# Head of the kernel: first four weight chunks staged in fp32 and cast on chip, AdaLN casts and matmuls split and reordered, last contraction step of the first four z chunks split by column half

A Trainium2 kernel in raw Bass for eight cores, reviewed for correctness before it was run.

## The reference

~~~python
import jax, jax.numpy as jnp
from jax import lax
import numpy as np
D_MODEL = 1024
BATCH = 32
SEQ = 2048
DEPTH = 1
CHUNK = 64
EXPAND = 2
E_TOTAL = EXPAND * D_MODEL
E_POOL = E_TOTAL // 2
E_CONV = E_TOTAL // 2
POOL_WINDOWS = (2, 4, 8, 16)
N_POOL_GROUPS = len(POOL_WINDOWS)
POOL_GROUP = E_POOL // N_POOL_GROUPS
CONV_K = 3
N_BRANCHES = 2
RMS_EPS = 1e-6
IN_SPLITS = (E_POOL, E_POOL,
             E_CONV, E_CONV, E_CONV, E_CONV,
             D_MODEL, D_MODEL)
IN_WIDTH = sum(IN_SPLITS)
kernel_name = "hybrid_pool_shortconv_gated_merge_adaln"
def rmsnorm(x, g):
    xf = x.astype(jnp.float32)
    r = lax.rsqrt(jnp.mean(xf * xf, axis=-1, keepdims=True) + RMS_EPS)
    return (xf * r).astype(x.dtype) * g
def split_cols(z):
    idx = np.cumsum(IN_SPLITS)[:-1].tolist()
    return jnp.split(z, idx, axis=-1)
def multiscale_pool_residual(u, pool_w):
    b, s, _ = u.shape
    uf = u.astype(jnp.float32)
    cs = jnp.pad(jnp.cumsum(uf, axis=1), ((0, 0), (1, 0), (0, 0)))
    pos = jnp.arange(1, s + 1, dtype=jnp.float32)
    groups = []
    for gi, w in enumerate(POOL_WINDOWS):
        sl = slice(gi * POOL_GROUP, (gi + 1) * POOL_GROUP)
        c_g = cs[:, :, sl]
        lagged = jnp.pad(c_g, ((0, 0), (w, 0), (0, 0)))[:, : s + 1]
        wsum = c_g[:, 1:] - lagged[:, 1:]
        cnt = jnp.minimum(pos, float(w))[None, :, None]
        groups.append(wsum / cnt - uf[:, :, sl])
    pooled = jnp.stack(groups, axis=2)
    mixed = jnp.einsum("bsgi,gio->bsgo", pooled, pool_w.astype(jnp.float32))
    return mixed.reshape(b, s, E_POOL).astype(u.dtype)
def causal_depthwise_conv(v, k, bias):
    s = v.shape[1]
    vp = jnp.pad(v, ((0, 0), (CONV_K - 1, 0), (0, 0)))
    out = bias
    for j in range(CONV_K):
        out = out + vp[:, j:j + s] * k[j]
    return out
def setup_inputs(seed: int = 0) -> dict:
    key = jax.random.key(seed)
    ks = jax.random.split(key, 16)
    f32 = jnp.float32
    nrm = lambda k, shape, sc: jax.random.normal(k, shape, f32) * sc
    return {
        "x": nrm(ks[0], (BATCH, SEQ, D_MODEL), 1.0),
        "c": nrm(ks[1], (BATCH, D_MODEL), 1.0),
        "ada_w": nrm(ks[2], (DEPTH, D_MODEL, 3 * D_MODEL), 0.2 * D_MODEL ** -0.5),
        "ada_b": nrm(ks[3], (DEPTH, 3 * D_MODEL), 0.02),
        "norm_g": 1.0 + nrm(ks[4], (DEPTH, D_MODEL), 0.05),
        "w_in": nrm(ks[5], (DEPTH, D_MODEL, IN_WIDTH), D_MODEL ** -0.5),
        "b_in": nrm(ks[6], (DEPTH, IN_WIDTH), 0.02),
        "pool_w": nrm(ks[7], (DEPTH, N_POOL_GROUPS, POOL_GROUP, POOL_GROUP), POOL_GROUP ** -0.5),
        "pool_scale": 1.0 + nrm(ks[8], (DEPTH, E_POOL), 0.1),
        "conv_w": nrm(ks[9], (DEPTH, CONV_K, E_CONV), CONV_K ** -0.5),
        "conv_b": nrm(ks[10], (DEPTH, E_CONV), 0.02),
        "w_out_a": nrm(ks[11], (DEPTH, E_POOL, D_MODEL), E_POOL ** -0.5),
        "w_out_b": nrm(ks[12], (DEPTH, E_CONV, D_MODEL), E_CONV ** -0.5),
        "w_o": nrm(ks[13], (DEPTH, D_MODEL, D_MODEL), D_MODEL ** -0.5),
        "final_g": 1.0 + nrm(ks[14], (D_MODEL,), 0.05),
    }
def reference(x, c, ada_w, ada_b, norm_g, w_in, b_in, pool_w, pool_scale,
              conv_w, conv_b, w_out_a, w_out_b, w_o, final_g):
    c_act = jax.nn.silu(c)
    for l in range(DEPTH):
        mod = c_act @ ada_w[l] + ada_b[l]
        shift, scale, gate = jnp.split(mod, 3, axis=-1)
        h = rmsnorm(x, norm_g[l]) * (1.0 + scale[:, None, :]) + shift[:, None, :]
        z = h @ w_in[l] + b_in[l]
        a_v, a_g, b_B, b_C, b_v, b_g, m_a, m_b = split_cols(z)
        y_a = multiscale_pool_residual(a_v, pool_w[l]) * pool_scale[l] * jax.nn.silu(a_g)
        o_a = y_a @ w_out_a[l]
        y_b = b_B * causal_depthwise_conv(b_C * b_v, conv_w[l], conv_b[l]) * jax.nn.silu(b_g)
        o_b = y_b @ w_out_b[l]
        merged = jax.nn.sigmoid(m_a) * o_a + jax.nn.sigmoid(m_b) * o_b
        x = x + gate[:, None, :] * (merged @ w_o[l])
    return rmsnorm(x, final_g)
~~~

## The kernel before

This version passed the check below.

Parts that the change does not touch are left out, as marked.

~~~python
import numpy as np
from contextlib import ExitStack
import concourse.bass as bass
import concourse.mybir as mybir
from concourse.bass_utils import run_bass_kernel_spmd
F32 = mybir.dt.float32
BF16 = mybir.dt.bfloat16
I32 = mybir.dt.int32
AF = mybir.ActivationFunctionType
ALU = mybir.AluOpType
D = 1024
SEQ = 2048
NCORES = 8
TP = 1024
NWS = 72
NSLOT = 8
EPS = 1e-6
WINDOWS = (2, 4, 8, 16)
class Buf:
    __slots__ = ("name", "w", "r")
    def __init__(self, name):
        self.name = name
        self.w = None
        self.r = {}
class Prog:
    ENGS = ("pe", "act", "dve", "pool", "sp")
    def __init__(self, nc, stack):
# ... lines 28 to 33 left out
        for e in ("pe", "act", "dve", "pool"):
            self.esem[e] = stack.enter_context(nc.semaphore("s_" + e))
        self.dsem = {}
        self.dcnt = {}
    def _waits(self, eng, reads, writes):
        need = {}
        def add(tok):
            if tok is None:
                return
            s, v = tok
            if eng == "pe" and s == ("e", "pe"):
                return
            if need.get(s, 0) < v:
                need[s] = v
        for b in reads:
            add(b.w)
        for b in writes:
            add(b.w)
            for t in b.r.items():
                add(t)
        out = []
        kn = self.known[eng]
# ... lines 56 to 75 left out
    def dma(self, eng, semname, fn, reads=(), writes=()):
        if semname not in self.dsem:
            self.dsem[semname] = self.stack.enter_context(self.nc.semaphore("d_" + semname))
# ... lines 79 to 81 left out
        s = ("d", semname)
        if prev > 0 and self.known[eng].get(s, 0) < prev:
            self.known[eng][s] = prev
            waits.append((s, prev))
# ... lines 86 to 90 left out
    def final_wait(self, eng):
        waits = [(("d", n), v) for n, v in self.dcnt.items() if v > 0]
        self.q[eng].append((None, waits, None, 0))
    def _sem(self, s):
        kind, name = s
        return self.esem[name] if kind == "e" else self.dsem[name]
    def emit(self):
        nc = self.nc
        with nc.Block() as block:
            def run(engname):
                def body(e):
                    for fn, waits, s, inc in self.q[engname]:
                        for (ws, wv) in waits:
                            e.wait_ge(self._sem(ws), wv)
                        if fn is None:
                            continue
                        ins = fn(e)
                        ins.then_inc(self._sem(s), inc)
                return body
            block.tensor(run("pe"))
            block.scalar(run("act"))
            block.vector(run("dve"))
            block.gpsimd(run("pool"))
            block.sync(run("sp"))
def build_nc(nseq):
    NT = nseq * SEQ
    NPASS = NT // TP
    nc = bass.Bass("TRN2", target_bir_lowering=False)
    dt_in = lambda n, sh: nc.dram_tensor(n, sh, F32, kind="ExternalInput").ap()
    x_d = dt_in("x", [NT, D])
    xt_d = dt_in("xT", [8, 128, NT])
    cT_d = dt_in("cT", [128, 8 * nseq])
    ws_d = dt_in("ws", [NWS, 128, 1024])
    wvt_d = dt_in("wvt", [128, 8192])
    adaw_d = dt_in("adaw", [8, 2, 128, 1024])
# ... lines 126 to 130 left out
    y_d = nc.dram_tensor("y", [NT, D], F32, kind="ExternalOutput").ap()
    wb_d = nc.dram_tensor("wb", [NWS + 8, 128, 1024], BF16, kind="Internal").ap()
    rs_d = nc.dram_tensor("rs", [NPASS, 1024], F32, kind="Internal").ap()
    gd_d = nc.dram_tensor("gd", [nseq, 1024], BF16, kind="Internal").ap()
    with ExitStack() as st:
        P = Prog(nc, st)
        sbt = lambda n, sh, dt: st.enter_context(nc.sbuf_tensor("sb_" + n, sh, dt))
        pst = lambda n, sh, dt: st.enter_context(nc.psum_tensor("ps_" + n, sh, dt))
        bufs = lambda n, k: [Buf("%s%d" % (n, i)) for i in range(k)]
        hT = [sbt("hT%d" % i, [128, 8, TP], BF16) for i in range(2)]
        ya = sbt("ya", [128, 8, TP], BF16)
        yb = sbt("yb", [128, 8, TP], BF16)
        mg = sbt("mg", [128, 8, TP], BF16)
        wsl = [sbt("wsl%d" % i, [128, 8, 128], BF16) for i in range(NSLOT)]
        wo = sbt("wo", [128, 8, 1024], BF16)
        gbc = sbt("gbc", [128, 1024], BF16)
# ... lines 147 to 150 left out
        scb = sbt("scb", [128, 8, nseq], BF16)
        mod = sbt("mod", [128, 8, nseq], F32)
        Asc = sbt("Asc", [128, 8, nseq], F32)
        ab1 = sbt("ab1", [128, 8], F32)
        bvb = sbt("bvb", [128, 8], BF16)
# ... lines 156 to 159 left out
        XT = [sbt("xt%d" % i, [128, 1024], F32) for i in range(2)]
        XF = [sbt("xf%d" % i, [128, 1024], F32) for i in range(2)]
        rb = sbt("rb", [128, 1024], F32)
        XNB = [rb[:, i * 512:(i + 1) * 512].bitcast(BF16) for i in range(2)]
        junk = sbt("junk", [128, 1024], BF16)
        NXN = 4
        XN = [sbt("xn%d" % i, [128, 1024], F32) for i in range(NXN)]
        stat = sbt("stat", [128, 3, 8], F32)
        nwt = sbt("nwt", [128, 32], F32)
        T1 = [sbt("t1_%d" % i, [128, TP], F32) for i in range(2)]
        T2 = [sbt("t2_%d" % i, [128, TP], F32) for i in range(2)]
        T3 = [sbt("t3_%d" % i, [128, TP], F32) for i in range(2)]
        V = [sbt("v_%d" % i, [128, TP + 2], F32) for i in range(2)]
        U = [sbt("u_%d" % i, [128, TP + 16], F32) for i in range(2)]
        SA = sbt("sa", [128, TP + 16], F32)
        SB = sbt("sb", [128, TP + 16], F32)
        pw = fgbc[:].bitcast(BF16).rearrange("p (g k n) -> p g k n", g=4, k=2)
        Vh = sbt("vh", [128, 8, 2], F32)
        Uh = sbt("uh", [128, 8, 16], F32)
        tfix = sbt("tfix", [128, 16], F32)
        NZ = 4
        Z = [pst("z%d" % i, [128, 1024], F32) for i in range(NZ)]
        bZ = bufs("z", NZ)
        bhT = [bufs("hT0_", 8), bufs("hT1_", 8)]
        braw = bufs("raw", 8)
        bya = bufs("ya", 8)
        byb = bufs("yb", 8)
        bmg = bufs("mg", 8)
        bws = bufs("ws", NSLOT)
        bwb = bufs("wb", NWS + 8)
        bwv = bufs("wv", 8)
        brs = bufs("rs", NPASS)
        bgd = Buf("gd")
        bada = bufs("ada", 16)
        badz = Buf("adz")
        bhalf = Buf("zhalf")
        bstg = bufs("stg", 12)
        bss = bufs("ss", 8)
        brr = bufs("rr", 8)
        bwvt = bufs("wvt", 4)
        badg = bufs("adg", 4)
        bconst = Buf("const")
        bident = Buf("ident")
        bcT = Buf("cT")
        bscb = Buf("scb")
        bab1 = Buf("ab1")
        bfg = Buf("fg")
        bcv = Buf("cvec")
        bbf = Buf("bfold")
        bbv = Buf("bvb")
        bpw = Buf("pw")
        bwo = bufs("wo", 8)
        bmod = bufs("mod", 8)
        bgbc = Buf("gbc")
        bXT = bufs("xt", 2)
        bXF = bufs("xf", 2)
        brb = Buf("rb")
        bXNB = bufs("xnb", 2)
        bjunk = Buf("junk")
        bXN = bufs("xn", NXN)
        bst = bufs("stat", 3)
        bnwp = bufs("nwp", 2)
        bnwt = bufs("nwt", 2)
        bT1 = bufs("t1_", 2)
        bT2 = bufs("t2_", 2)
        bT3 = bufs("t3_", 2)
        bV = bufs("v", 2)
        bU = bufs("u", 2)
        bSA = Buf("sa")
        bSB = Buf("sb")
        bVh = bufs("vh", 8)
        bUh = bufs("uh", 8)
        btfix = Buf("tfix")
        def c_bin(zc):
            return cvec[:, 32 + zc:33 + zc]
# ... lines 235 to 259 left out
        def weights_in(p):
            out = [w for s in steps(p) for w in weights_of(s)]
            for j in range(8):
                if p == 0 and j == 0:
                    out += [("z", 56), ("b", 0), ("z", 48), ("a", 0)]
                else:
                    out += [("a", j), ("z", 48 + j), ("b", j), ("z", 56 + j)]
            return out
        order = [w for w in weights_in(0) if w[0] != "f"]
        place = {w: n for n, w in enumerate(order)}
        for c in range(8):
            place[("f", c)] = NWS + c
        stream = [(p, w) for p in range(NPASS) for w in weights_in(p) if p > 0 or w[0] != "f"]
        branch = [w for w in order if w[0] == "z" and w[1] < 48]
        late = set(branch[0:16] + [w for w in order if w not in branch and w[1] % 2 == 1])
        def from_input(n):
            p, w = stream[n]
            return p == 0 or (p == 1 and w in late)
        def keeps(n):
            p, w = stream[n]
            return (p == 1) if w in late else (p == 0)
        extras = []
        def issue_w(n, behind=()):
            if n >= len(stream):
                return
            slot = n % NSLOT
            at = place[stream[n][1]]
            dst = wsl[slot]
            if from_input(n):
                P.dma("pool", "w%d" % slot,
                      lambda e: e.dma_start(out=dst[:].rearrange("p k n -> p (k n)"), in_=ws_d[at]),
                      reads=list(behind), writes=[bws[slot]])
            else:
                P.dma("sp", "v%d" % slot,
                      lambda e: e.dma_start(out=dst[:].rearrange("p k n -> p (k n)"), in_=wb_d[at]),
                      reads=[bwb[at]], writes=[bws[slot]])
            if extras:
                extras.pop(0)()
        def keep_w(n):
            if not keeps(n):
                return
            slot = n % NSLOT
            at = place[stream[n][1]]
            P.dma("act", "k%d" % slot,
                  lambda e: e.dma_start(out=wb_d[at], in_=wsl[slot][:].rearrange("p k n -> p (k n)")),
                  reads=[bws[slot]], writes=[bwb[at]])
        later = []
        def after(steps_on, fn):
            later.append([steps_on, fn])
        def tick():
            due = [f for f in later if f[0] <= 1]
            rest = [f for f in later if f[0] > 1]
            later[:] = rest
            for f in rest:
                f[0] -= 1
            for f in due:
                f[1]()
        stage = [(XT[0], bXT[0]), (XT[1], bXT[1]), (T1[0], bT1[0]), (T1[1], bT1[1]),
                 (T2[0], bT2[0]), (T2[1], bT2[1]), (T3[0], bT3[0]), (T3[1], bT3[1])]
        adat = [(ya if m < 4 else yb)[:].rearrange("p k n -> p (k n)")[:, (m % 4) * 2048:(m % 4 + 1) * 2048]
                .rearrange("p (s k n) -> p s k n", s=2, k=8) for m in range(8)]
        half16 = lambda t, i: t[:, 2 * i:2 * i + 2, :].bitcast(F32).rearrange("p k n -> p (k n)")
        astage = [(half16(mg, i), bstg[i]) for i in range(4)] + [(half16(wo, i), bstg[4 + i]) for i in range(4)]
        astage += [(half16(hT[1], i), bstg[8 + i]) for i in range(4)] + [(XN[i][:], bXN[i]) for i in range(4)]
        zrot = {"n": 0}
        wpos = {"n": 0}
        tcnt = {"n": 0}
        def next_z():
            i = zrot["n"] % NZ
            zrot["n"] += 1
            return i
        def next_t():
            ti = tcnt["n"] % 2
            tcnt["n"] += 1
            return ti
        def take_w(p, expect):
            n = wpos["n"]
            assert stream[n] == (p, expect), (stream[n], p, expect)
            keep_w(n)
            wpos["n"] += 1
            return n
        def mm_chunk(e, zb, w, src):
            ins = None
            for k in range(8):
                for sblk in range(2):
                    ins = e.matmul(Z[zb][:, sblk * 512:(sblk + 1) * 512], w[:, k, :],
                                   src[:, k, sblk * 512:(sblk + 1) * 512], start=(k == 0), stop=(k == 7))
            return ins
        def z_mm(p, zc):
            own = p == 0 and zc < 8
            zb = next_z()
            hb = p % 2
            if own:
                w = hT[1][:, zc, :].rearrange("p (k n) -> p k n", k=8)
                P.op("pe", lambda e: mm_chunk(e, zb, w, hT[hb]), reads=[bwv[zc - zc % 2], bwv[zc - zc % 2 + 1]] + bhT[hb],
                     writes=[bZ[zb]])
                return zb
            n = take_w(p, ("f" if zc < 8 else "z", zc))
            slot = n % NSLOT
            P.op("pe", lambda e: mm_chunk(e, zb, wsl[slot], hT[hb]), reads=[bws[slot]] + bhT[hb], writes=[bZ[zb]])
            issue_w(n + NSLOT)
            return zb
        def o_mm(p, kind, j, ysb, bysb):
            n = take_w(p, (kind, j))
            slot = n % NSLOT
            zb = next_z()
            P.op("pe", lambda e: mm_chunk(e, zb, wsl[slot], ysb), reads=[bws[slot]] + bysb, writes=[bZ[zb]])
            issue_w(n + NSLOT)
            return zb
        def rstd(ss, out, breads, bout):
            P.op("dve", lambda e: e.tensor_scalar(out=ss, in0=ss, scalar1=1.0 / D, scalar2=EPS,
                                                  op0=ALU.mult, op1=ALU.add), reads=breads, writes=breads)
            k = ss.shape[1]
            P.op("pool", lambda e: e.tensor_tensor(out=out, in0=ss, in1=mhalf[:, 0:k], op=ALU.pow),
                 reads=breads + [bconst], writes=[bout])
        def head():
            P.dma("act", "s0", lambda e: e.dma_start(out=cvec[:], in_=cv_d), writes=[bcv])
            P.dma("act", "s1", lambda e: e.dma_start(out=cT[:], in_=cT_d), writes=[bcT])
            for t in range(8):
                buf, bb = stage[t]
                P.dma("sp", "xs%d" % t,
                      lambda e, buf=buf, t=t: e.dma_start(out=buf[:], in_=x_d[t * 128:(t + 1) * 128, :]),
                      writes=[bb])
            P.op("pool", lambda e: e.memset(mhalf[:], -0.5), writes=[bconst])
            P.op("pool", lambda e: e.memset(ident[:], 0.0), writes=[bident])
            P.op("pool", lambda e: e.affine_select(out=ident[:], in_=ident[:], pattern=[[-1, 128]],
                                                   compare_op=ALU.not_equal, fill=1.0, base=0, channel_multiplier=1),
                 reads=[bident], writes=[bident])
            P.op("pool", lambda e: e.iota(invi[:], pattern=[[1, 16]], base=1, channel_multiplier=0),
                 writes=[btfix])
            for n in range(4):
                issue_w(n)
            for h in range(16):
                P.dma("sp", "ah%d" % h,
                      lambda e, h=h: e.dma_start(out=astage[h][0], in_=adaw_d[h // 2][h % 2]), writes=[astage[h][1]])
            P.op("dve", lambda e: e.tensor_copy(out=invc[:], in_=invi[:]), reads=[btfix], writes=[bconst])
            P.op("dve", lambda e: e.reciprocal(out=invc[:], in_=invc[:]), reads=[bconst], writes=[bconst])
            P.op("dve", lambda e: e.tensor_scalar(out=ab1[:], in0=cvec[:, 8:16], scalar1=1.0, scalar2=None,
                                                  op0=ALU.add), reads=[bcv], writes=[bab1])
            P.op("dve", lambda e: e.tensor_copy(out=bvb[:], in_=cvec[:, 32:40]), reads=[bcv], writes=[bbv])
            def square(t):
                buf, bb = stage[t]
                P.op("act", lambda e: e.activation(out=junk[:], in_=buf[:], func=AF.Square, accum_out=stat[:, 0, t:t + 1]),
                     reads=[bb], writes=[bjunk, bss[t]])
            def rms(t):
                rstd(stat[:, 0, t:t + 1], stat[:, 1, t:t + 1], [bss[t]], brr[t])
            def norm(t):
                buf, bb = stage[t]
                xnb = XNB[t % 2]
                P.op("dve", lambda e: e.tensor_scalar(out=xnb, in0=buf[:], scalar1=stat[:, 1, t:t + 1],
                                                      scalar2=None, op0=ALU.mult),
                     reads=[bb, brr[t], bss[t], bst[0], bst[1]], writes=[bXNB[t % 2]])
            def turn(t):
                xnb = XNB[t % 2]
                zb = next_z()
                PT = Z[zb][:, 0:512].bitcast(BF16).rearrange("p (f t) -> p f t", t=128)
                def tr(e):
                    ins = None
                    for fc in range(8):
                        ins = e.transpose(PT[:, fc, :], xnb[:, fc * 128:(fc + 1) * 128], ident[:])
                    return ins
                P.op("pe", tr, reads=[bXNB[t % 2], bident], writes=[bZ[zb]])
                return zb, PT
            def evac(t, zb, PT):
                P.op("dve", lambda e: e.tensor_copy(out=hT[0][:, :, t * 128:(t + 1) * 128], in_=PT),
                     reads=[bZ[zb]], writes=[braw[t]])
            for t in range(8):
                square(t)
                if t == 4:
                    P.op("act", lambda e: e.activation(out=scb[:].rearrange("p k b -> p (k b)"), in_=cT[:], func=AF.Silu),
                         reads=[bcT], writes=[bscb])
            turned = []
            rms(0)
            for t in range(8):
                if t + 1 < 8:
                    rms(t + 1)
                norm(t)
                turned.append(turn(t))
                if t > 0:
                    evac(t - 1, *turned[t - 1])
            evac(7, *turned[7])
        def cast_ada(m):
            for s in (1, 0):
                src, bsrc = astage[2 * m + s]
                dst = adat[m][:, s, :, :].rearrange("p k n -> p (k n)")
                if s == 1:
                    P.op("act", lambda e, src=src, dst=dst: e.activation(out=dst, in_=src, func=AF.Copy), reads=[bsrc],
                         writes=[bada[2 * m + s]])
                else:
                    P.op("dve", lambda e, src=src, dst=dst: e.tensor_copy(out=dst, in_=src), reads=[bsrc],
                         writes=[bada[2 * m + s]])
        def head_z():
            ns = [take_w(0, w) for w in (("z", 24), ("z", 32), ("z", 40), ("z", 16))]
            zbs = [next_z() for _ in ns]
            za = zbs[3]
            def ada(m):
                cast_ada(m)
                ps = Z[za][:, 512:512 + 2 * nseq].rearrange("p (s b) -> p s b", s=2)
                def mm(e):
                    ins = None
                    for s in range(2):
                        for k in range(8):
                            ins = e.matmul(ps[:, s, :], adat[m][:, s, k, :], scb[:, k, :],
                                           start=(k == 0), stop=(k == 7))
                    return ins
                P.op("pe", mm, reads=[bada[2 * m], bada[2 * m + 1], bscb], writes=[badz] + ([bZ[za]] if m == 0 else []))
                P.op("dve", lambda e: e.tensor_scalar(out=mod[:, m, :], in0=ps[:, 0, :], scalar1=cvec[:, m:m + 1],
                                                      scalar2=None, op0=ALU.add),
                     reads=[badz, bcv], writes=[bmod[m]])
                P.op("dve", lambda e: e.tensor_scalar(out=Asc[:, m, :], in0=ps[:, 1, :], scalar1=ab1[:, m:m + 1],
                                                      scalar2=cvec[:, 24 + m:25 + m], op0=ALU.add, op1=ALU.mult),
                     reads=[badz, bcv, bab1], writes=[bmod[m]])
                P.op("dve", lambda e: e.tensor_scalar(out=hT[0][:, m, :], in0=hT[0][:, m, :],
                                                      scalar1=Asc[:, m, 0:1], scalar2=mod[:, m, 0:1],
                                                      op0=ALU.mult, op1=ALU.add),
                     reads=[bmod[m]] + braw, writes=[bhT[0][m]])
            def part(e, m, c, sblk):
                return e.matmul(Z[zbs[c]][:, sblk * 512:(sblk + 1) * 512], wsl[ns[c] % NSLOT][:, m, :],
                                hT[0][:, m, sblk * 512:(sblk + 1) * 512], start=(m == 0), stop=(m == 7))
            def run(pairs):
                def mm(e):
                    ins = None
                    for m, c, sblk in pairs:
                        ins = part(e, m, c, sblk)
                    return ins
                return mm
            bw4 = [bws[n % NSLOT] for n in ns]
            def zk(m):
                if m < 7:
                    P.op("pe", run([(m, c, s) for c in range(4) for s in range(2) if (c, s) != (3, 1)]),
                         reads=bw4 + [bhT[0][m]], writes=[bZ[zb] for zb in zbs[0:3]] + [bhalf])
                    return
                for c in range(3):
                    P.op("pe", run([(7, c, 0), (7, c, 1)]), reads=[bw4[c], bhT[0][7]], writes=[bZ[zbs[c]]])
                P.op("pe", run([(7, 3, 0)]), reads=[bw4[3], bhT[0][7]], writes=[bhalf])
                P.op("pe", run([(k, 3, 1) for k in range(8)]), reads=[bw4[3]] + bhT[0], writes=[badz, bhalf, bZ[za]])
            ada(0)
            for m in range(8):
                if m + 1 < 8:
                    ada(m + 1)
                zk(m)
            extras.append(lambda: P.dma(
                "pool", "spw", lambda e: e.dma_start(out=pw.rearrange("p g k n -> p (g k n)"), in_=pw_d),
                writes=[bpw]))
            for g in (3, 2, 1, 0):
                extras.append(lambda g=g: P.dma(
                    "pool", "swv%d" % g,
                    lambda e: e.dma_start(out=mg[:, 2 * g:2 * g + 2, :].rearrange("p k n -> p (k n)"),
                                          in_=wvt_d[:, g * 2048:(g + 1) * 2048]), writes=[bwvt[g], bstg[g]]))
            for q in range(4):
                extras.append(lambda q=q: P.dma(
                    "pool", "sag%d" % q,
                    lambda e: e.dma_start(out=wo[:, 2 * q:2 * q + 2, :].rearrange("p k n -> p (k n)"),
                                          in_=adag_d[:, q * 2048:(q + 1) * 2048]), writes=[badg[q], bstg[4 + q]]))
            for n in ns:
                issue_w(n + NSLOT)
            return zbs
        def fold(g):
            for h in range(2):
                zb = next_z()
                def mm(e, h=h, zb=zb):
                    ins = None
                    for kl in range(4):
                        kt = h * 4 + kl
                        for ih in range(2):
                            ins = e.matmul(Z[zb][:, kl * 256:(kl + 1) * 256],
                                           mg[:, g * 2 + ih, kt * 128:(kt + 1) * 128], pw[:, g, ih, :],
                                           start=(ih == 0), stop=(ih == 1))
                    return ins
                P.op("pe", mm, reads=[bpw, bwvt[g], bmg[2 * g], bmg[2 * g + 1]], writes=[bZ[zb]])
                src = Z[zb][:].rearrange("p (k o n) -> p o k n", k=4, o=2)
                dst = hT[1][:, 2 * g:2 * g + 2, h * 512:(h + 1) * 512].rearrange("p o (k n) -> p o k n", k=4)
                if h == 0:
                    P.op("act", lambda e, src=src, dst=dst: e.activation(out=dst, in_=src, func=AF.Copy),
                         reads=[bZ[zb]], writes=[bwv[2 * g]])
                else:
                    P.op("dve", lambda e, src=src, dst=dst: e.tensor_copy(out=dst, in_=src),
                         reads=[bZ[zb]], writes=[bwv[2 * g + 1]])
            if g == 3:
                zc = next_z()
                def mb(e):
                    ins = None
                    for c in range(8):
                        for ih in range(2):
                            ins = e.matmul(Z[zc][:, c:c + 1], pw[:, c // 2, ih, (c % 2) * 128:(c % 2 + 1) * 128],
                                           bvb[:, c - c % 2 + ih:c - c % 2 + ih + 1], start=(ih == 0), stop=(ih == 1))
                    return ins
                P.op("pe", mb, reads=[bpw, bbv], writes=[bZ[zc]])
                P.op("dve", lambda e: e.tensor_copy(out=bfold[:], in_=Z[zc][:, 0:8]), reads=[bZ[zc]], writes=[bbf])
        def keep_fold(g):
            for c in (2 * g, 2 * g + 1):
                P.dma("sp", "wf%d" % c, lambda e, c=c: e.dma_start(out=wb_d[NWS + c], in_=hT[1][:, c, :]),
                      reads=[bwv[2 * g], bwv[2 * g + 1]], writes=[bwb[NWS + c]])
        def gate():
            zb = next_z()
            row = XF[0]
            res = XF[1][:, 0:512].bitcast(BF16)
            def mm(e):
                ins = None
                for h in range(2):
                    for k in range(8):
                        ins = e.matmul(Z[zb][0:nseq, h * 512:(h + 1) * 512], scb[:, k, :],
                                       wo[:, k, h * 512:(h + 1) * 512], start=(k == 0), stop=(k == 7))
                return ins
            P.op("pe", mm, reads=badg + [bscb], writes=[bZ[zb]])
            P.op("dve", lambda e: e.tensor_tensor(out=res[0:nseq, :], in0=Z[zb][0:nseq, :], in1=row[0:nseq, :],
                                                  op=ALU.add),
                 reads=[bZ[zb], bXF[0]], writes=[bXF[1]])
            P.dma("sp", "gd", lambda e: e.dma_start(out=gd_d, in_=res[0:nseq, :]), reads=[bXF[1]], writes=[bgd])
            load_wo(0)
        def load_wo(b):
            P.dma("sp", "gb", lambda e: e.dma_start(out=gbc[:], in_=gd_d[b:b + 1, :].to_broadcast([128, 1024])),
                  reads=[bgd], writes=[bgbc])
            def dma_k(k):
                P.dma("pool", "swo%d" % k,
                      lambda e: e.dma_start(out=wo[:, k, :], in_=wo_d[:, k * 1024:(k + 1) * 1024]),
                      writes=[bwo[k]] + ([badg[k // 2]] if k % 2 == 0 else []))
            def scale_k(k):
                P.op("dve", lambda e: e.tensor_tensor(out=wo[:, k, :], in0=wo[:, k, :], in1=gbc[:], op=ALU.mult),
                     reads=[bwo[k], bgbc], writes=[bwo[k]])
            for k in range(8):
# ... lines 581 to 591 left out
        def load_x(p, t):
            buf, bb, sem = stat_tile(p, t)
            src = x_d[p * TP:(p + 1) * TP, :].rearrange("(q t) d -> t q d", t=8)[t]
            P.dma("sp", sem, lambda e: e.dma_start(out=buf[:], in_=src), writes=[bb])
        def prep_front(p, t):
            buf, bb, _ = stat_tile(p, t)
            q = p % 2
            P.op("act", lambda e: e.activation(out=junk[:], in_=buf[:], func=AF.Square,
                                               accum_out=stat[:, q, t:t + 1]),
                 reads=[bb], writes=[bjunk, bst[q]])
# ... lines 602 to 604 left out
        def prep_rb(p):
            P.dma("sp", "rs", lambda e: e.dma_start(out=rs_d[p].rearrange("(q t) -> q t", t=8), in_=stat[:, 2, :]),
                  reads=[bst[2]], writes=[brs[p]])
            P.dma("sp", "rb", lambda e: e.dma_start(out=rb[:], in_=rs_d[p:p + 1, :].to_broadcast([128, 1024])),
                  reads=[brs[p]], writes=[brb] + (bXNB if p == 1 else []))
        def load_xf(p, fc):
            s = fc % 2
            P.dma("sp", "xf%d" % s,
                  lambda e: e.dma_start(out=XF[s][:], in_=xt_d[fc][:, p * TP:(p + 1) * TP]), writes=[bXF[s]])
        def prep_back(p, fc):
            s = fc % 2
            hb = p % 2
            b = (p * TP) // SEQ
            P.op("dve", lambda e: e.scalar_tensor_tensor(out=XF[s][:], in0=XF[s][:], scalar=Asc[:, fc, b:b + 1],
                                                         in1=rb[:], op0=ALU.mult, op1=ALU.mult),
                 reads=[bXF[s], brb, bmod[fc]], writes=[bXF[s]])
            P.op("act", lambda e: e.activation(out=hT[hb][:, fc, :], in_=XF[s][:], func=AF.Identity,
                                               scale=1.0, bias=mod[:, fc, b:b + 1]),
                 reads=[bXF[s], bmod[fc]], writes=[bhT[hb][fc]] + (bwv if p == 1 else []))
        def conv_chunk(p, j, hooks=(), pre=None):
            half = p % 2
            ti = next_t()
            t1, t2, t3, v = T1[ti], T2[ti], T3[ti], V[ti]
            if half == 0:
                P.op("dve", lambda e: e.memset(v[:, 0:2], 0.0), writes=[bV[ti]])
            else:
                P.op("dve", lambda e: e.tensor_copy(out=v[:, 0:2], in_=Vh[:, j, :]), reads=[bVh[j]], writes=[bV[ti]])
            zC = pre[0] if pre else z_mm(p, 24 + j)
            P.op("act", lambda e: e.activation(out=t1[:], in_=Z[zC][:], func=AF.Identity, bias=c_bin(24 + j), scale=1.0),
                 reads=[bZ[zC], bcv], writes=[bT1[ti]])
            for f in hooks[0:1]:
                f()
            zv = pre[1] if pre else z_mm(p, 32 + j)
            P.op("dve", lambda e: e.scalar_tensor_tensor(out=v[:, 2:TP + 2], in0=Z[zv][:], scalar=c_bin(32 + j),
                                                         in1=t1[:], op0=ALU.add, op1=ALU.mult),
                 reads=[bZ[zv], bT1[ti], bcv], writes=[bV[ti]])
            if half == 0:
                P.op("dve", lambda e: e.tensor_copy(out=Vh[:, j, :], in_=v[:, TP:TP + 2]), reads=[bV[ti]],
                     writes=[bVh[j]])
            zg = pre[2] if pre else z_mm(p, 40 + j)
            P.op("act", lambda e: e.activation(out=t2[:], in_=Z[zg][:], func=AF.Silu, bias=c_bin(40 + j), scale=1.0),
                 reads=[bZ[zg], bcv], writes=[bT2[ti]])
            for f in hooks[1:2]:
                f()
            P.op("act", lambda e: e.activation(out=t3[:], in_=v[:, 2:TP + 2], func=AF.Identity, scale=c_cw(j, 2),
                                               bias=c_cb(j)),
                 reads=[bV[ti], bcv], writes=[bT3[ti]])
            P.op("dve", lambda e: e.scalar_tensor_tensor(out=t3[:], in0=v[:, 1:TP + 1], scalar=c_cw(j, 1), in1=t3[:],
                                                         op0=ALU.mult, op1=ALU.add),
                 reads=[bV[ti], bT3[ti], bcv], writes=[bT3[ti]])
            P.op("dve", lambda e: e.scalar_tensor_tensor(out=t3[:], in0=v[:, 0:TP], scalar=c_cw(j, 0), in1=t3[:],
                                                         op0=ALU.mult, op1=ALU.add),
                 reads=[bV[ti], bT3[ti], bcv], writes=[bT3[ti]])
            zB = pre[3] if pre else z_mm(p, 16 + j)
            P.op("dve", lambda e: e.scalar_tensor_tensor(out=t3[:], in0=Z[zB][:], scalar=c_bin(16 + j), in1=t3[:],
                                                         op0=ALU.add, op1=ALU.mult),
                 reads=[bZ[zB], bT3[ti], bcv], writes=[bT3[ti]])
            P.op("dve", lambda e: e.tensor_tensor(out=yb[:, j, :], in0=t3[:], in1=t2[:], op=ALU.mult),
                 reads=[bT3[ti], bT2[ti]], writes=[byb[j]])
        def pool_A(p, g):
            half = p % 2
            for ci in range(2):
                c = 2 * g + ci
                u = U[ci]
                if half == 0:
                    P.op("dve", lambda e, u=u: e.memset(u[:, 0:16], 0.0), writes=[bU[ci]])
                else:
                    P.op("dve", lambda e, u=u, c=c: e.tensor_copy(out=u[:, 0:16], in_=Uh[:, c, :]), reads=[bUh[c]],
                         writes=[bU[ci]])
                zb = z_mm(p, c)
                P.op("act", lambda e, u=u, zb=zb, c=c: e.activation(out=u[:, 16:TP + 16], in_=Z[zb][:],
                                                                   func=AF.Identity, bias=bfold[:, c:c + 1], scale=1.0),
                     reads=[bZ[zb], bbf], writes=[bU[ci]])
# ... lines 678 to 765 left out
        def tail_mm(p, t):
            buf, bb, _ = tile_of(p, t)
            zb = next_z()
            def mm(e, ks):
                ins = None
                for dh in range(2):
# ... lines 772 to 818 left out
        def tail_final(p):
# ... lines 820 to 828 left out
            cols = [slice(0, 512), slice(512, 1024)]
            def mm(h):
                def run(e):
                    ins = None
                    for k in range(8):
# ... lines 834 to 836 left out
                P.op("pe", run, reads=bmg + bwo + [bZ[zb]], writes=[bzh[1]] if h else [bZ[zb]])
            def add(h):
                P.op("dve", lambda e: e.tensor_tensor(out=buf[:, cols[h]], in0=Z[zb][:, cols[h]], in1=buf[:, cols[h]],
                                                      op=ALU.add),
# ... lines 841 to 989 left out
        tail_final(NPASS - 1)
        P.final_wait("sp")
        P.emit()
    assert len(order) == NWS
# ... lines 994 to 1033 left out
_NC_CACHE = {}
def kernel(**inputs):
    B = np.asarray(inputs["x"]).shape[0]
# ... lines 1037 to 1045 left out
~~~

## The change

The change shortens the start-up path. The first four weight chunks are loaded as fp32 by the sync queue into the idle `V` and `U` buffers and cast into `wsl[0..3]` on ScalarE and VectorE, instead of being cast by DMAs from the pool queue. The AdaLN casts are issued one step ahead of their matmuls, the last cast is shared between the two engines, and each AdaLN matmul waits only for its own half. The last modulation of `hT[0]` is done in two column halves, so that TensorE can run most of the final contraction step while the second half is still being produced.

~~~diff
--- before.py
+++ after.py
@@ -191,8 +191,10 @@
         brs = bufs("rs", NPASS)
         bgd = Buf("gd")
         bada = bufs("ada", 16)
         badz = Buf("adz")
+        badl = Buf("adl")
+        bhl = Buf("hlo")
         bhalf = Buf("zhalf")
         bstg = bufs("stg", 12)
         bss = bufs("ss", 8)
         brr = bufs("rr", 8)
@@ -313,8 +315,9 @@
             for f in rest:
                 f[0] -= 1
             for f in due:
                 f[1]()
+        wst = [(V[0][:, 0:1024], bV[0]), (V[1][:, 0:1024], bV[1]), (U[0][:, 0:1024], bU[0]), (U[1][:, 0:1024], bU[1])]
         stage = [(XT[0], bXT[0]), (XT[1], bXT[1]), (T1[0], bT1[0]), (T1[1], bT1[1]),
                  (T2[0], bT2[0]), (T2[1], bT2[1]), (T3[0], bT3[0]), (T3[1], bT3[1])]
         adat = [(ya if m < 4 else yb)[:].rearrange("p k n -> p (k n)")[:, (m % 4) * 2048:(m % 4 + 1) * 2048]
                 .rearrange("p (s k n) -> p s k n", s=2, k=8) for m in range(8)]
@@ -387,9 +390,11 @@
                  reads=[bident], writes=[bident])
             P.op("pool", lambda e: e.iota(invi[:], pattern=[[1, 16]], base=1, channel_multiplier=0),
                  writes=[btfix])
             for n in range(4):
-                issue_w(n)
+                at = place[stream[n][1]]
+                P.dma("sp", "hw%d" % n, lambda e, n=n, at=at: e.dma_start(out=wst[n][0], in_=ws_d[at]),
+                      writes=[wst[n][1]])
             for h in range(16):
                 P.dma("sp", "ah%d" % h,
                       lambda e, h=h: e.dma_start(out=astage[h][0], in_=adaw_d[h // 2][h % 2]), writes=[astage[h][1]])
             P.op("dve", lambda e: e.tensor_copy(out=invc[:], in_=invi[:]), reads=[btfix], writes=[bconst])
@@ -427,8 +432,11 @@
                 square(t)
                 if t == 4:
                     P.op("act", lambda e: e.activation(out=scb[:].rearrange("p k b -> p (k b)"), in_=cT[:], func=AF.Silu),
                          reads=[bcT], writes=[bscb])
+            for n in range(2):
+                P.op("act", lambda e, n=n: e.activation(out=wsl[n][:].rearrange("p k n -> p (k n)"), in_=wst[n][0],
+                                                        func=AF.Copy), reads=[wst[n][1]], writes=[bws[n]])
             turned = []
             rms(0)
             for t in range(8):
                 if t + 1 < 8:
@@ -437,13 +445,21 @@
                 turned.append(turn(t))
                 if t > 0:
                     evac(t - 1, *turned[t - 1])
             evac(7, *turned[7])
+            for n in range(2, 4):
+                P.op("dve", lambda e, n=n: e.tensor_copy(out=wsl[n][:].rearrange("p k n -> p (k n)"), in_=wst[n][0]),
+                     reads=[wst[n][1]], writes=[bws[n]])
         def cast_ada(m):
             for s in (1, 0):
                 src, bsrc = astage[2 * m + s]
                 dst = adat[m][:, s, :, :].rearrange("p k n -> p (k n)")
-                if s == 1:
+                if m == 7 and s == 1:
+                    P.op("act", lambda e, src=src, dst=dst: e.activation(out=dst[:, 0:384], in_=src[:, 0:384],
+                                                                         func=AF.Copy), reads=[bsrc], writes=[bada[15]])
+                    P.op("dve", lambda e, src=src, dst=dst: e.tensor_copy(out=dst[:, 384:1024], in_=src[:, 384:1024]),
+                         reads=[bsrc], writes=[badl])
+                elif (s == 1) != (m == 7):
                     P.op("act", lambda e, src=src, dst=dst: e.activation(out=dst, in_=src, func=AF.Copy), reads=[bsrc],
                          writes=[bada[2 * m + s]])
                 else:
                     P.op("dve", lambda e, src=src, dst=dst: e.tensor_copy(out=dst, in_=src), reads=[bsrc],
@@ -452,28 +468,35 @@
             ns = [take_w(0, w) for w in (("z", 24), ("z", 32), ("z", 40), ("z", 16))]
             zbs = [next_z() for _ in ns]
             za = zbs[3]
             def ada(m):
-                cast_ada(m)
                 ps = Z[za][:, 512:512 + 2 * nseq].rearrange("p (s b) -> p s b", s=2)
-                def mm(e):
-                    ins = None
-                    for s in range(2):
+                def mm(s):
+                    def go(e):
+                        ins = None
                         for k in range(8):
                             ins = e.matmul(ps[:, s, :], adat[m][:, s, k, :], scb[:, k, :],
                                            start=(k == 0), stop=(k == 7))
-                    return ins
-                P.op("pe", mm, reads=[bada[2 * m], bada[2 * m + 1], bscb], writes=[badz] + ([bZ[za]] if m == 0 else []))
+                        return ins
+                    P.op("pe", go, reads=[bada[2 * m + s], bscb] + ([badl] if 2 * m + s == 15 else []),
+                         writes=[badz] + ([bZ[za]] if m == 0 else []))
+                mm(0)
+                mm(1)
+                if m + 1 < 7:
+                    cast_ada(m + 1)
                 P.op("dve", lambda e: e.tensor_scalar(out=mod[:, m, :], in0=ps[:, 0, :], scalar1=cvec[:, m:m + 1],
                                                       scalar2=None, op0=ALU.add),
                      reads=[badz, bcv], writes=[bmod[m]])
                 P.op("dve", lambda e: e.tensor_scalar(out=Asc[:, m, :], in0=ps[:, 1, :], scalar1=ab1[:, m:m + 1],
                                                       scalar2=cvec[:, 24 + m:25 + m], op0=ALU.add, op1=ALU.mult),
                      reads=[badz, bcv, bab1], writes=[bmod[m]])
-                P.op("dve", lambda e: e.tensor_scalar(out=hT[0][:, m, :], in0=hT[0][:, m, :],
-                                                      scalar1=Asc[:, m, 0:1], scalar2=mod[:, m, 0:1],
-                                                      op0=ALU.mult, op1=ALU.add),
-                     reads=[bmod[m]] + braw, writes=[bhT[0][m]])
+                for c0, c1, bh in ([(0, 1024, bhT[0][m])] if m < 7 else [(0, 512, bhl), (512, 1024, bhT[0][m])]):
+                    P.op("dve", lambda e, c0=c0, c1=c1: e.tensor_scalar(
+                        out=hT[0][:, m, c0:c1], in0=hT[0][:, m, c0:c1], scalar1=Asc[:, m, 0:1],
+                        scalar2=mod[:, m, 0:1], op0=ALU.mult, op1=ALU.add),
+                        reads=[bmod[m]] + braw, writes=[bh])
+                if m == 6:
+                    cast_ada(7)
             def part(e, m, c, sblk):
                 return e.matmul(Z[zbs[c]][:, sblk * 512:(sblk + 1) * 512], wsl[ns[c] % NSLOT][:, m, :],
                                 hT[0][:, m, sblk * 512:(sblk + 1) * 512], start=(m == 0), stop=(m == 7))
             def run(pairs):
@@ -488,12 +511,14 @@
                 if m < 7:
                     P.op("pe", run([(m, c, s) for c in range(4) for s in range(2) if (c, s) != (3, 1)]),
                          reads=bw4 + [bhT[0][m]], writes=[bZ[zb] for zb in zbs[0:3]] + [bhalf])
                     return
-                for c in range(3):
-                    P.op("pe", run([(7, c, 0), (7, c, 1)]), reads=[bw4[c], bhT[0][7]], writes=[bZ[zbs[c]]])
-                P.op("pe", run([(7, 3, 0)]), reads=[bw4[3], bhT[0][7]], writes=[bhalf])
-                P.op("pe", run([(k, 3, 1) for k in range(8)]), reads=[bw4[3]] + bhT[0], writes=[badz, bhalf, bZ[za]])
+                P.op("pe", run([(k, 3, 1) for k in range(7)]), reads=[bw4[3]] + bhT[0][0:7], writes=[badz])
+                P.op("pe", run([(7, c, 0) for c in range(4)]), reads=[bhl], writes=[bZ[zb] for zb in zbs[0:3]] + [bhalf])
+                for c in range(4):
+                    P.op("pe", run([(7, c, 1)]), reads=[bhT[0][7]],
+                         writes=[bZ[zbs[c]]] if c < 3 else [badz, bhalf, bZ[za]])
+            cast_ada(0)
             ada(0)
             for m in range(8):
                 if m + 1 < 8:
                     ada(m + 1)
~~~

## The check

The check is the build for the chip, then a run in the instruction-level simulator with its race detector on. The run must end, and the outputs must be finite and agree with the reference within bounds. The ways it can end:

A. it passes
B. a data race: two accesses to the same memory (SBUF, PSUM or DRAM) that nothing orders, a PSUM bank conflict among them
C. a semaphore race: a wait that different increments can meet, or an increment or clear that is not ordered with a wait and can change what the wait sees
D. deadlock or hang: instructions wait on each other for ever, whether the build finds the cycle, the simulator stops, or the run times out
E. NaN or inf turns up in an output or on the way
F. wrong values: finite, but they differ from the reference by more than the check allows
G. a read of memory that was never written or still holds another tile's data, or an access out of bounds
H. the build refuses the kernel: no space, an operand or instruction that the hardware rules do not allow, or a check of the builder such as low-precision accumulation
I. the chip stops the program with an error

## The review, before the run

Apart from each DMA's wait on the previous DMA that used its own semaphore, the ordering comes from the `reads`/`writes` lists. An access missing from a list leaves no token for later writers, and on "pe" a same-engine token is skipped because program order covers it.

**Staging, safe.** `hw0..3` write `V[i][:, 0:1024]` and `U[i][:, 0:1024]` under `bV`/`bU`. The casts read those and write `bws[n]`. The later memsets of `v[:, 0:2]` and `u[:, 0:16]` write `bV`/`bU`, so they wait for the casts. Shapes are 128x1024 on both sides. Four more semaphores are added, `hw0..3`.

**AdaLN casts, safe.** For m<7, s=1 goes to act and s=0 to dve. For m=7, act takes columns 0:384 (`bada[15]`) and all of s=0 (`bada[14]`), while dve takes 384:1024 (`badl`). `mm(1)` of m=7 reads both `bada[15]` and `badl`. Each m is cast exactly once: 0 before the loop, 1..6 inside `ada(m-1)`, 7 at the end of `ada(6)`. No wait cycle appears.

**`badz` and PSUM, safe.** `mm(0)` waits for the DVE reads of the previous `ps`, and `mm(1)` follows on PE. The s=1 group starts after the s=0 group has finished, so clearing the bank's written bits loses nothing. The first op of `zk(7)` writes `badz`, so it waits for the mod and Asc reads before `(0,3,1)` starts over in bank 1 of `za`. Its group is completed by `(7,3,1)`, and no other group opens in that bank between them.

**Split `hT[0][7]`, safe.** `bhl` covers columns 0:512. The second half writes `bhT[0][7]` later on the same engine, so later readers of `bhT[0][7]` are covered for both halves. Each `bZ` receives its final token from the `(7,c,1)` op, and the evacuations wait on that.

**`wsl[0..3]`, least trusted.** The old `zk(7)` listed `bw4[c]` or `bw4[3]` as a read in every op. The new one lists it only in the first:
- `run([(k, 3, 1) for k in range(7)])` reads `[bw4[3]]`.
- `run([(7, c, 0) for c in range(4)])` has `reads=[bhl]`.
- `run([(7, c, 1)])` has `reads=[bhT[0][7]]`.

The last five ops still read `wsl[ns[c] % NSLOT][:, 7, :]` through `part`. For read-after-write the omission is harmless, since PE already waited on `bw4` in `zk(0)`. For write-after-read it is not. The latest PE token in `bws[0..2].r` is now that of `zk(6)`, and in `bws[3].r` that of the first op of `zk(7)`.

`head_z` ends with `for n in ns: issue_w(n + NSLOT)`. Here n is 0..3, so chunks 8..11 go to slots 0..3. `from_input` is true in pass 0, so a pool DMA overwrites the whole slot, row k=7 included, with `writes=[bws[slot]]` and no `behind`. It therefore waits only for `zk(6)`.

Nothing else holds the pool queue back. The extras popped between those DMAs wait at most for early AdaLN staging loads and readers, not for the end of `zk(7)`.

The window is real. After `zk(6)` PE has 7+4+4 matmuls of 512 columns, about 3.2 µs at 215 ns each. Per the Trainium skill's DMA page, a pool-issued DMA has a first byte at about 1 µs. New weights can land in slot 0 before `(7,0,0)` and `(7,0,1)` load theirs. Even without that overlap, no semaphore orders the write after the reads, so a race detector should report it before any output is compared. Undetected, it would give finite wrong values in the first z chunks.

Chances: A 6%, B 86%, C 1%, D 1%, E 1%, F 3%, G 1%, H 1%, I 0%.

Forecast: B

## The result

The version failed with a data race.

~~~text
RaceCondition: Single-core race (core 0)
WRITE(sb_wsl0) without proper synchronization with prior op READ(sb_wsl0) which is PE instruction #253, but this WRITE is only synchronized with PE instructions through #241. The current op is SDMA packets on SWDGE queue 0 (qPoolDynamic) engines 0,1,2,3,4,5,6,7,8,9,10,11,12,13,14,15 (#4 on engine 0).
Prior Instruction I-334 :  PE Matmult out=[dt.float32@ps_z0_set+512:[[1024, 128], [1, 512]]] in=[dt.bfloat16@sb_hT0_set+7680:[[8192, 128], [1, 512]], dt.bfloat16@sb_wsl0_set+896:[[1024, 128], [1, 128]]] start_tensor_calc=False stop_tensor_calc=True tile_size=(128, 128) tile_position=(0, 0)  update:S[s_pe]++1
Current Instruction I-17947 :  PL DMACopy out=[dt.bfloat16@sb_wsl0_set:[[1024, 128], [1, 1024]]] in=[dt.float32@ws_set+1048576:[[1024, 128], [1, 1024]]] queue=qPoolDynamic mode=Copy oob_is_err=True cce_op=AluOpType.bypass single_packet=False ant_dge_precooked=False  update:S[d_w0]+=16
~~~

## The repair

A later version passed the same check. Against the failing version:

~~~diff
--- before.py
+++ after.py
@@ -507,21 +507,21 @@
                     return ins
                 return mm
             bw4 = [bws[n % NSLOT] for n in ns]
             def zk(m):
                 if m < 7:
                     P.op("pe", run([(m, c, s) for c in range(4) for s in range(2) if (c, s) != (3, 1)]),
                          reads=bw4 + [bhT[0][m]], writes=[bZ[zb] for zb in zbs[0:3]] + [bhalf])
                     return
                 P.op("pe", run([(k, 3, 1) for k in range(7)]), reads=[bw4[3]] + bhT[0][0:7], writes=[badz])
-                P.op("pe", run([(7, c, 0) for c in range(4)]), reads=[bhl], writes=[bZ[zb] for zb in zbs[0:3]] + [bhalf])
+                P.op("pe", run([(7, c, 0) for c in range(4)]), reads=bw4 + [bhl], writes=[bZ[zb] for zb in zbs[0:3]] + [bhalf])
                 for c in range(4):
-                    P.op("pe", run([(7, c, 1)]), reads=[bhT[0][7]],
+                    P.op("pe", run([(7, c, 1)]), reads=[bw4[c], bhT[0][7]],
                          writes=[bZ[zbs[c]]] if c < 3 else [badz, bhalf, bZ[za]])
             cast_ada(0)
             ada(0)
             for m in range(8):
                 if m + 1 < 8:
                     ada(m + 1)
                 zk(m)
             extras.append(lambda: P.dma(
                 "pool", "spw", lambda e: e.dma_start(out=pw.rearrange("p g k n -> p (g k n)"), in_=pw_d),
~~~

## Why

**The fault.** In this program a DMA waits on tokens found through the `reads` and `writes` lists, and on the previous DMA that used its own semaphore. The old `zk(7)` listed `bw4[c]` or `bw4[3]` in every op. The new one lists it only in the first: `run([(k, 3, 1) for k in range(7)])` has `reads=[bw4[3]] + bhT[0][0:7]`.

The next op, `run([(7, c, 0) for c in range(4)])`, has `reads=[bhl]`. The four ops `run([(7, c, 1)])` have `reads=[bhT[0][7]]`. Through `part` all five still read `wsl[ns[c] % NSLOT][:, 7, :]`, but they leave no read token in `bws`.

TensorE's read-after-write is safe, because it waited for the casts into `wsl` in `zk(0)`. The writer that comes afterwards is not. At the end of `head_z`, `for n in ns: issue_w(n + NSLOT)` refills slots 0 to 3 with chunks 8 to 11. For slot 0 the latest PE token in `bws[0].r` is that of `zk(6)`.

**The message, counted out.** One count per transpose or matmul reproduces both numbers:
- `turn` issues 8 transposes for each of 8 tiles, 64 in all.
- `ada` issues 16 matmuls for each of 8 values of m, 128 in all. `ada(7)` precedes `zk(6)` in the code.
- `zk(0)` to `zk(6)` issue 7 matmuls each, 49 in all.

The sum is 241, so #241 is the last matmul of `zk(6)`. In `zk(7)`, #242 to #248 are the seven `(k, 3, 1)` matmuls, #249 to #252 are `(7, c, 0)`, and #253 is `(7, 0, 1)`.

The operands agree. `sb_wsl0_set+896` is 7·128, row k=7 of slot 0. `sb_hT0_set+7680` is 7·1024+512, the second half of chunk 7. The output is columns from 512 of `ps_z0`. The write reads `ws_set+1048576`, which is 8·128·1024, chunk 8. It overwrites all 1024 columns of slot 0.

The matmul #249, `(7, 0, 0)`, is also after #241 and equally unordered against this write. The message names the last reader. By the code, slots 1 and 2 have the same hole, and slot 3 has it after #248. No tool text shown reports those.

**The repair.** `reads=[bw4[c], bhT[0][7]]` on the last four ops registers each slot's final reader. The refill of slot c then waits for `(7, c, 1)`. PE matmuls complete in program order, so that wait covers #249 to #252 as well. By this reasoning this line alone removes the reported race; that is not run.

`reads=bw4 + [bhl]` on the `(7, c, 0)` op declares a true read, but the later tokens on the same engine already cover it. The two lines are the whole repair, and the version passed with both.

This is a cure. The DMA gains a real semaphore wait on the last reader, and by the code PE should gain no new wait. The staging through `V` and `U`, the AdaLN cast order and the column split stayed as they were, so the check shows no fault in them.

**Not settled.** The body of `P.op` is left out above; that it stores the newest read token per semaphore is inferred from use and from the #241 count. Whether the simulator's bytes were damaged is not shown.

## On a chip

By the code it can do harm on a chip too: no semaphore orders the refill of slots 0 to 3 after the last reads of row k=7, so new weights could enter the first four z chunks and give finite wrong values. The Trainium skill's DMA page puts the first byte of a pool-issued DMA at about 1 µs, while #249 and #253 have seven and eleven matmuls of 512 columns between them and #241. Whether a given run is hit depends on timing and is not run.

## The review in hindsight

The review forecast the right letter and the right place. The deciding step was to separate two uses of `bw4`: "For read-after-write the omission is harmless, since PE already waited on `bw4` in `zk(0)`. For write-after-read it is not." It then followed the missing tokens to the next writer, `issue_w(n + NSLOT)`, and named `zk(6)` as the last PE point the DMA waits for. The tool's #241 is exactly the end of `zk(6)`.

One sentence is loose. "It therefore waits only for `zk(6)`" holds for slots 0 to 2 as far as PE goes; the write token of the cast into the slot is waited for as well. The refill of slot 3 waits for the first op of `zk(7)`, as the review's own earlier line about `bws[3].r` implies. The count from 64+128+49 was also available from the printed code and, taking one count per matmul and no earlier PE work in the left-out lines, would have pinned the two instructions before the run.

## What to carry to other kernels

When an op is split or reordered, compare the buffers each new piece touches with its declared `reads` and `writes`, piece by piece. A read that needs no wait of its own must still be declared, unless a later token that the next writer waits on already covers it, because the next writer of that buffer waits on declared tokens. Among PE matmuls, which complete in program order, the last reader before a slot is refilled is the one that counts; its token does not by itself cover readers on other engines or DMAs. Find the refill and ask which instructions its waits really reach.
